# A change to a kernel

A Trainium2 kernel in raw Bass. Each change is traced through the code before it is run; then its result is given, and at the end why.

## The inputs

From the reference program:

~~~python
D_MODEL = 1024
BATCH = 1
SEQ = 256
DEPTH = 2
HEAD_DIM = 64
N_HEADS = D_MODEL // HEAD_DIM
N_HEADS_A = N_HEADS // 2
N_KV_A = N_HEADS_A // 4
N_HEADS_B = N_HEADS - N_HEADS_A
D_FF = 4 * D_MODEL
GRID_W = 64
AXIAL_THETA = 10000.0
ROPE_THETA = 500000.0
ROPE_DIM = HEAD_DIM // 4
BLOCK_Q = 128
DILATED_PATTERNS = ((128, 1), (512, 4), (2048, 16))
NORM_EPS = 1e-6
NEG_INF = -1e30
QA_W = N_HEADS_A * HEAD_DIM
KVA_W = N_KV_A * HEAD_DIM
QB_W = N_HEADS_B * HEAD_DIM
IN_W = QA_W + 2 * KVA_W + 3 * QB_W
MIX_W = QA_W + QB_W
D_A = D_MODEL // 2
HEAD_A = 64
N_HEADS_A_2 = D_A // HEAD_A
LORA_DECAY = 64
LORA_ICLR = 64
LORA_GATE = 128
N_DIR = 2
C_RWKV = 3 * D_A + N_DIR * LORA_DECAY + N_DIR * LORA_ICLR + LORA_GATE
RWKV_SPLITS = [D_A, 2 * D_A, 3 * D_A, 3 * D_A + N_DIR * LORA_DECAY,
               3 * D_A + N_DIR * LORA_DECAY + N_DIR * LORA_ICLR]
DECAY_SCALE = math.exp(-0.5)
GN_EPS = 64e-5
HEAD_B = 64
D_B = D_MODEL // 2
N_HEADS_B_2 = D_B // (2 * HEAD_B)
def setup_inputs(seed=0):
    out = dict(first_inputs(seed))
    for name, value in second_inputs(seed + 1).items():
        if name != "x":
            out[name + "_2"] = value
    return out
def setup_inputs(seed=0):
    import zlib
    import numpy as np
    out = dict(_drawn_inputs(seed))
    spreads = {}
    factors = {'q_norm': 4.014,
     'k_norm': 4.505,
     'out_norm_b': 2.768,
     'norm_ffn1_2': 4.372,
     'ln_x_g_2': 23.565,
     'ln_x_b_2': 21.74,
     'q_gain_2': 8.0,
     'k_gain_2': 8.0,
     'subln_g_2': 15.478,
     'norm_ffn2_2': 5.373}
    for name, (base, spread) in spreads.items():
        noise = np.random.default_rng([zlib.crc32(name.encode()), seed]).standard_normal(out[name].shape)
        drawn = base * np.exp(spread * noise) if base else spread * noise
        out[name] = __import__('jax').numpy.asarray(drawn.astype(out[name].dtype))
    for name, factor in factors.items():
        out[name] = (out[name] * factor).astype(out[name].dtype)
    return out
~~~

## The kernel

This version passes the check below. Parts that the changes do not touch are left out, as marked.

~~~python
from contextlib import ExitStack
import concourse.bass as bass
from concourse import mybir
F32 = mybir.dt.float32
ALU = mybir.AluOpType
ACT = mybir.ActivationFunctionType
AX = mybir.AxisListType
P = 128
S = 256
D = 1024
DT = D // P
NORM_EPS = 1e-6
BANK = 512
SLOT = 4096
class Core:
    def __init__(self, nc, ctx):
        self.nc = nc
        self.psum = ctx.enter_context(nc.psum_tensor("psum", [P, 8, BANK], F32))
# ... lines 19 to 27 left out
    def sem(self, name):
        s = self.nc.alloc_semaphore(name)
        self.used.append(s)
        return s
# ... lines 32 to 47 left out
def in_pairs(eng, n_chunks, first_slot, chunk, unrolled=0, after=0):
    pairs = n_chunks // 2
    begin, looped = after // 2, max(pairs - unrolled - after // 2, 0)
    def one(c, turn, place):
        chunk(c, turn, (first_slot + place) % 2)
# ... lines 53 to 62 left out
class Stream:
    def __init__(self, core, name, n_chunks, load, tiles, act_chunk, dve_chunk, first_slot=0, unrolled=0):
        self.core, self.n_chunks, self.load, self.tiles = core, n_chunks, load, tiles
# ... lines 66 to 75 left out
    def issue(self, sp, c, slot):
        for dst, src in self.load(c, slot):
            sp.dma_start(dst, src).then_inc(self.landed[slot], 16)
# ... lines 79 to 83 left out
    def run(self, then=None, squares=None, opening=None):
        core, n_tiles = self.core, self.n_tiles
# ... lines 86 to 90 left out
        with core.nc.Block() as block:
            @block.sync
            def _(sp):
                def chunk(c, turn, slot):
                    sp.wait_ge(ready[slot], n_tiles * (turn + 1))
                    self.issue(sp, c, slot)
                in_pairs(sp, *shape, chunk, self.unrolled, after=2)
                if then is not None:
                    for c in range(2):
                        slot = (then.first_slot + c) % 2
                        sp.wait_ge(ready[slot], n_tiles * (uses(slot) + 1))
                        then.issue(sp, c, slot)
            @block.tensor
            def _(pe):
# ... lines 105 to 110 left out
                def chunk(c, turn, slot):
                    pe.wait_ge(landed[slot], 16 * self.n_loads * (turn + 1))
                    pe.wait_ge(evacuated[slot], turn + 1)
                    for bank, products in zip(self.banks(slot), self.tiles(slot)):
                        for k, (lhsT, rhs) in enumerate(products):
                            last = pe.matmul(bank, lhsT, rhs, start=(k == 0), stop=(k == len(products) - 1))
# ... lines 117 to 119 left out
            def _(act):
# ... lines 121 to 124 left out
                def chunk(c, turn, slot):
                    self.act_chunk(act, c, turn, slot, self.banks(slot),
                                   lambda j: act.wait_ge(ready[slot], n_tiles * (turn + 1) + j + 1), act_done[slot])
# ... lines 128 to 130 left out
            def _(dve):
# ... lines 132 to 139 left out
                def chunk(c, turn, slot):
                    self.dve_chunk(dve, c, turn, slot, self.banks(slot),
                                   lambda j: dve.wait_ge(ready[slot], n_tiles * (turn + 1) + j + 1),
                                   act_done[slot]).then_inc(evacuated[slot], 1)
                in_pairs(dve, *shape, chunk, self.unrolled)
def norm_stage(core, name, src, dst, gains, groups, summing, width, loads=None):
# ... lines 146 to 153 left out
    with nc.Block() as block:
# ... lines 155 to 182 left out
        def _(dve):
# ... lines 184 to 188 left out
            for i, g in enumerate(groups):
# ... lines 190 to 192 left out
                for t in g:
                    dve.scalar_tensor_tensor(dst[:, t, :], src[:, t, :], gains(t), root[:, i, :],
                                             ALU.mult, ALU.mult)
def open_layer(core, name, load_params, gain, first_stream):
    nc = core.nc
    landed = core.sem(f"{name}_landed")
    with nc.Block() as block:
        @block.sync
        def _(sp):
            for dst, src in load_params:
                sp.dma_start(dst, src).then_inc(landed, 16)
# ... lines 204 to 213 left out
def scaled_tiles(core, dst, n_tiles, extra=None):
    def dve_chunk(dve, c, turn, slot, banks, ready, act_done):
        for j in range(n_tiles):
            ready(j)
            last = dve.tensor_tensor(dst[:, bass.ds(c * n_tiles + j, 1), :], banks[j].unsqueeze(1),
# ... lines 219 to 223 left out
def adding(core, name, n_tiles, scale, gain=None):
    if gain is None:
        def dve_chunk(dve, c, turn, slot, banks, ready, act_done):
# ... lines 227 to 236 left out
    def dve_chunk(dve, c, turn, slot, banks, ready, act_done):
# ... lines 238 to 246 left out
        for j in range(n_tiles):
            dve.wait_ge(act_done, n_tiles * turn + j + 1)
# ... lines 249 to 252 left out
    def act_chunk(act, c, turn, slot, banks, ready, act_done):
# ... lines 254 to 258 left out
def plain_stream(core, name, weight, layer, k_tiles, n_chunks, cols, src, act_chunk=None, dve_chunk=None, **options):
# ... lines 260 to 268 left out
class Background:
    def __init__(self, core, name, first_slot, n_chunks, load, pieces):
        self.core, self.first_slot, self.load, self.pieces, self.n_chunks = core, first_slot, load, pieces, n_chunks
        self.landed = [core.sem(f"{name}_landed{s}") for s in range(2)]
        self.made, self.copied, self.scaled = (core.sem(f"{name}_{x}") for x in ("made", "copied", "scaled"))
        self.n_loads = len(load(0, 0))
        self.at = {"pe": 0, "act": 0, "pool": 0}
    def issue(self, sp, c, slot):
        for dst, src in self.load(c, slot):
            sp.dma_start(dst, src).then_inc(self.landed[slot], 16)
    def release_slot(self, sp, c):
        sp.wait_ge(self.made, max(i for i, piece in enumerate(self.pieces) if piece[0] == c - 2) + 1)
# ... lines 281 to 283 left out
    def pe(self, pe, n):
        for i in range(self.at["pe"], self.at["pe"] + n):
            c, products, _ = self.pieces[i]
# ... lines 287 to 291 left out
            products = products(slot)
            for k, (lhsT, rhs) in enumerate(products):
                last = pe.matmul(self.core.psum[:, 6 + i % 2, 0:S], lhsT, rhs, start=(k == 0),
                                 stop=(k == len(products) - 1))
            last.then_inc(self.made, 1)
        self.at["pe"] += n
    def act(self, act, n):
        for i in range(self.at["act"], self.at["act"] + n):
            act.wait_ge(self.made, i + 1)
            act.activation(self.pieces[i][2], self.core.psum[:, 6 + i % 2, 0:S], ACT.Copy).then_inc(self.copied, 1)
# ... lines 302 to 313 left out
def rope_stage(core, proj, values, k_swapped, cst):
# ... lines 315 to 324 left out
    with nc.Block() as block:
# ... lines 326 to 343 left out
        def _(act):
            for i in range(len(v_tiles)):
                act.wait_ge(turned, i + 1)
                act.activation(values[:, :, i * P:(i + 1) * P],
                               core.psum[:, 4 + i % 2, 0:S].rearrange("p (k c) -> p k c", k=2),
                               ACT.Copy).then_inc(stored, 1)
            act.wait_ge(keys_swapped, 1)
            act.activation(k_swapped[:, :], core.psum[:, 6, 0:S], ACT.Copy)
# ... lines 352 to 370 left out
def attention_stage(core, proj, values, k_swapped, yT, cst, work):
# ... lines 372 to 400 left out
    def before(h):
        return sum(is_biased(i) for i in range(h + 1))
    with nc.Block() as block:
        @block.tensor
        def _(pe):
# ... lines 406 to 413 left out
            def turn(h):
# ... lines 415 to 432 left out
            for h in range(heads + DEEP):
                if h < heads:
                    scores(h)
                if 2 <= h < heads + 2:
                    turn(h - 2)
# ... lines 438 to 440 left out
        def _(act):
            def store(h):
# ... lines 443 to 445 left out
                act.activation(probsT[:, h % 2, :, :],
                               core.psum[:, 2 + h % 2, :].rearrange("p (k q) -> p k q", k=2),
                               ACT.Copy).then_inc(stored, 1)
# ... lines 449 to 462 left out
        def _(dve):
# ... lines 464 to 467 left out
            def peak(h):
# ... lines 469 to 472 left out
                if is_biased(h):
                    dve.tensor_tensor(biased_s[:, h % DEEP, :, :], scores, cst["window"], ALU.add)\
                       .then_inc(biased, 1)
                    dve.wait_ge(biased, before(h))
# ... lines 477 to 514 left out
def first_block(core, layers, w):
    nc = core.nc
    ctx = ExitStack()
    with ctx:
# ... lines 519 to 527 left out
        core.ones = cst["ones"]
# ... lines 529 to 550 left out
        with nc.Fori(0, layers) as layer:
            def relu_scaled(dve, c, turn, slot, banks, ready, act_done):
                for j in range(4):
                    ready(j)
                    if j == 0:
                        dve.wait_ge(squared[slot], turn + 1)
# ... lines 557 to 560 left out
            def squares(act, c, turn, slot, banks, ready, act_done):
                for j in range(4):
                    if j < 3:
                        act.wait_ge(scaled[slot], 3 * turn + j + 1)
                    else:
                        act.wait_ge(up.evacuated[slot], turn + 2)
# ... lines 567 to 582 left out
            project.run(then=out, squares=[core.sq[:, t, :] for t in range(DT)])
# ... lines 584 to 590 left out
            out.run(then=up, opening=out_opening)
            up.run(then=down, squares=[core.square_sum], opening=up_opening)
# ... lines 593 to 618 left out
def second_consts():
    p = Pack()
    for name, n in (("ident", P), ("ones", P), ("head_ones", P), ("alibi", 4 * 2 * S), ("keep", 2 * 2 * P),
                    ("first_level", 2 * P), ("levels", 2 * len(LEVELS) * P), ("eye64", 64), ("chunk_run", S),
# ... lines 623 to 625 left out
def swiglu_streams(core, name, w_gate_up, w_down, layer, uT, work, gain=None):
# ... lines 627 to 636 left out
    def act_chunk(act, c, turn, slot, banks, ready, act_done):
# ... lines 638 to 640 left out
    def dve_chunk(dve, c, turn, slot, banks, ready, act_done):
        gate, sigmoid = work[:, slot, 0:2, :], work[:, slot, 2:4, :]
        up = core.sq[:, 2 * slot:2 * slot + 2, :]
        for j in range(2):
# ... lines 645 to 650 left out
            dve.wait_ge(act_done, 2 * turn + j + 1)
# ... lines 652 to 660 left out
class DiffAttention:
# ... lines 662 to 665 left out
        self.core, self.pT, self.oT, self.cst, self.par, self.b = core, pT, oT, cst, par, b
# ... lines 667 to 701 left out
        core, b = self.core, self.b
# ... lines 703 to 751 left out
    def act(self, act, k):
        core, b = self.core, self.b
# ... lines 754 to 770 left out
        if 0 <= j < self.HEADS:
            act.wait_ge(self.turned_v, j + 1)
            act.activation(b["values"][:, :, j * P:(j + 1) * P],
                           core.psum[:, 6 + j % 2, 0:S].rearrange("p (k c) -> p k c", k=2),
                           ACT.Copy).then_inc(self.stored_v, 1)
# ... lines 776 to 786 left out
        if part == 3:
# ... lines 788 to 790 left out
            act.activation(b["probsT"], core.psum[:, 6, :].rearrange("p (k q) -> p k q", k=2), ACT.Copy)\
               .then_inc(self.stored, 1)
        if part == 4:
            act.wait_ge(self.weighed, j + 1)
            act.activation(self.oT[:, j, :], core.psum[:, 7, 0:S], ACT.Copy).then_inc(self.stored, 1)
    def dve(self, dve, k):
        core, b, par, lam = self.core, self.b, self.par, self.b["lam"]
# ... lines 798 to 844 left out
def token_mixer(core, pT, mixed, mu):
    step = core.sem("shift_steps")
    n_steps = [0]
    def mix(dve, part):
        a, b = 5 * part, 5 * part + 5
        def then(ins):
            n_steps[0] += 1
            ins.then_inc(step, 1)
            dve.wait_ge(step, n_steps[0])
        dve.tensor_copy(mixed[:, a:b, 0:1], pT[:, a:b, 1:2])
        dve.tensor_copy(mixed[:, a:b, S - 1:S], pT[:, a:b, S - 2:S - 1])
        then(dve.tensor_tensor(mixed[:, a:b, 1:S - 1], pT[:, a:b, 0:S - 2], pT[:, a:b, 2:S], ALU.add))
        then(dve.scalar_tensor_tensor(mixed[:, a:b, :], mixed[:, a:b, :], 0.5, pT[:, a:b, :],
# ... lines 858 to 863 left out
def diff_projection(core, w_in, layer, pT, first_slot):
# ... lines 865 to 870 left out
    def products(j):
        return lambda s: [(slot_view(s)[:, k, j * P:(j + 1) * P], core.hT[:, k, :]) for k in range(DT)]
    return Background(core, "diff_project", first_slot, 3, load,
                      [(i // 4, products(i % 4), pT[:, DQ_TILE + i, :]) for i in range(12)])
def scan_inputs_stage(core, pT, b, cst, par, mix, beside):
# ... lines 876 to 890 left out
    with nc.Block() as block:
# ... lines 892 to 924 left out
        def _(act):
# ... lines 926 to 928 left out
            for i, (kind, g, n) in enumerate(items):
# ... lines 930 to 932 left out
                if kind == "gate":
                    act.activation(b["gate"][:, n, :], src, ACT.Copy).then_inc(lora_used, 1)
                else:
                    dst, bias = (b["decay"], par["w0"]) if kind == "decay" else (b["rate"], par["a0"])
                    act.activation(dst[:, g, n, :], src, ACT.Sigmoid, bias=bias[:, 4 * g + n:4 * g + n + 1])\
# ... lines 938 to 944 left out
        def _(dve):
            n_steps = [0]
            def then(ins):
                n_steps[0] += 1
                ins.then_inc(step, 1)
                dve.wait_ge(step, n_steps[0])
            mix(dve, 2).then_inc(mixed, 1)
            then(mix(dve, 1))
            for n in range(4):
                last = dve.tensor_scalar(b["kk"][:, n, :], pT[:, K_TILE + n, :], par["k_k"][:, n:n + 1], None, ALU.mult)
            then(last)
# ... lines 956 to 958 left out
            for g in range(2):
                for n in range(4):
                    src, dst = b["decay"][:, g, n, :], b["sum"][:, g, n, :]
                    if g == 1:
                        src, dst = src[:, ::-1], dst[:, ::-1]
                    last = dve.tensor_tensor_scan(dst, run, src, 0.0, ALU.mult, ALU.add)
            dve.wait_ge(lora_used, 16)
            for g in range(2):
                for n in range(4):
                    last = dve.tensor_scalar(b["key"][:, g, n, :], b["rate"][:, g, n, :], 1.0,
                                             par["k_a"][:, n:n + 1], ALU.subtract, ALU.mult)
            then(last)
            for g in range(2):
                last = dve.scalar_tensor_tensor(b["key"][:, g, :, :], b["key"][:, g, :, :], 1.0,
                                                pT[:, K_TILE:K_TILE + 4, :], ALU.add, ALU.mult)
            then(last)
            then(dve.tensor_tensor(core.sq[:, 4:8, :], b["key"][:, 0, :, :], b["key"][:, 1, :, :], ALU.add))
# ... lines 976 to 980 left out
            then(dve.tensor_scalar(core.root[:, 0:4, :], core.root[:, 0:4, :], 1e-12, None, ALU.max))
            then(dve.reciprocal(core.root[:, 0:4, :], core.root[:, 0:4, :]))
# ... lines 983 to 988 left out
def scan_operands_stage(core, pT, b, cst, beside):
    nc = core.nc
    exped = core.sem("operands_exped")
    step = core.sem("operands_steps")
    fed = core.sem("operands_ready")
    turned = core.sem("operands_turned")
    stored = core.sem("operands_stored")
    a_t, r_t = b["ar"][:, 0], b["ar"][:, 1]
    jobs = []
    for tt in range(2):
        jobs.append((lambda n: pT[:, V_TILE + n, :], tt, b["v_tok"][:, tt, :], 0))
    for i, (src, dst) in enumerate(((a_t, b["rx"]), (b["rate"], b["b_tok"]), (b["key"], b["k_tok"]))):
        for g in range(2):
            for tt in range(2):
                out = dst[:, tt, g, :, 0:64] if i == 0 else dst[:, tt, g, :]
                jobs.append((lambda n, s=src, g=g: s[:, g, n, :], tt, out, (1, 5, 7)[i] + g))
    pieces_at = {0: 1, 2: 2, 6: 1, 8: 1, 12: 1}
    BANKS = 6
    with nc.Block() as block:
        @block.gpsimd
        def _(pool):
            beside.pool(pool, 6)
        @block.scalar
        def _(act):
            for g in range(2):
                act.activation(b["decay"][:, g], b["decay"][:, g], ACT.Exp, scale=-DECAY_SCALE).then_inc(exped, 1)
                act.activation(b["incl"][:, g], b["sum"][:, g], ACT.Exp, scale=-DECAY_SCALE).then_inc(exped, 1)
                act.wait_ge(exped, 3 * g + 2)
                act.activation(b["sum"][:, g], b["sum"][:, g], ACT.Exp, scale=DECAY_SCALE).then_inc(exped, 1)
            for i, (_, _, out, _) in enumerate(jobs):
                beside.act(act, pieces_at.get(i, 0))
                if i % 2:
                    act.wait_ge(turned, i + 1)
                    bank = core.psum[:, i % BANKS, :]
                    if len(out.shape) == 3:
                        bank = bank.rearrange("p (h c) -> p h c", c=64)
                    act.activation(out, bank, ACT.Copy).then_inc(stored, 1)
        @block.vector
        def _(dve):
            neg = -1.0
            for g in range(2):
                dve.wait_ge(exped, 3 * g + 1)
                dve.scalar_tensor_tensor(a_t[:, g], b["decay"][:, g], neg, b["kk"][:, :, :], ALU.mult, ALU.mult)\
                   .then_inc(fed, 1)
            for g in range(2):
                dve.wait_ge(exped, 3 * g + 2)
                dve.tensor_tensor(r_t[:, g], b["incl"][:, g], pT[:, R_TILE:R_TILE + 4, :], ALU.mult).then_inc(fed, 1)
                end = CH - 1 if g == 0 else 0
                dve.tensor_copy(b["whole"][:, g], b["incl"][:, g].rearrange("p n (c t) -> p n c t", t=CH)[:, :, :, end])
            for g in range(2):
                dve.tensor_tensor(b["rate"][:, g], b["rate"][:, g], b["kk"][:, :, :], ALU.mult).then_inc(step, 1)
                dve.wait_ge(exped, 3 * g + 3)
                dve.wait_ge(step, g + 1)
                dve.tensor_tensor(b["rate"][:, g], b["rate"][:, g], b["sum"][:, g], ALU.mult).then_inc(fed, 1)
            for g in range(2):
                dve.tensor_tensor(b["key"][:, g], b["key"][:, g], b["sum"][:, g], ALU.mult).then_inc(fed, 1)
            for i, (_, _, out, _) in enumerate(jobs):
                if i % 2 == 0:
                    dve.wait_ge(turned, i + 1)
                    bank = core.psum[:, i % BANKS, :]
                    if len(out.shape) == 3:
                        bank = bank.rearrange("p (h c) -> p h c", c=64)
                    dve.tensor_copy(out, bank).then_inc(step, 1)
        @block.tensor
        def _(pe):
            for i, (src, tt, out, needs) in enumerate(jobs):
                beside.pe(pe, pieces_at.get(i, 0))
                if needs:
                    pe.wait_ge(fed, needs)
                if i >= BANKS:
                    if i % 2:
                        pe.wait_ge(stored, (i - BANKS) // 2 + 1)
                    else:
                        pe.wait_ge(step, 2 + (i - BANKS) // 2 + 1)
                for n in range(4):
                    last = pe.transpose(core.psum[:, i % BANKS, n * P:(n + 1) * P], src(n)[:, tt * P:(tt + 1) * P],
                                        cst["ident"])
                last.then_inc(turned, 1)
def chunk_stage(core, b, cst, bufs, diff):
    nc = core.nc
    made = core.sem("chunk_made")
    act_took = core.sem("chunk_act_took")
# ... lines 1071 to 1087 stand in the diff
    plain_joins = [s for s in steps if s.startswith("join")][:-1]
    rounds = [(tt, j) for tt in range(2) for j in range(2)]
# ... lines 1090 to 1095 stand in the diff
        return ap.unsqueeze(1).broadcast_to([ap.shape[0], n, ap.shape[1]])
    def gh(g):
        return core.psum[:, 3 * g:3 * g + 2, 0:S].rearrange("p c (n w v) -> p c n w v", n=2, w=2)
    with nc.Block() as block:
        @block.tensor
        def _(pe):
            def head(q, j):
                return 2 * j + q // 2, slice(64 * (q % 2), 64 * (q % 2) + 64), 4 * j + q
            def product(left, tt, j, g, q, bank):
                n, half, _ = head(q, j)
                cols = slice(tt * P, (tt + 1) * P)
                return pe.matmul(core.psum[:, bank, (q // 2) * S:(q // 2 + 1) * S], left[half, g, n, cols],
                                 b["ar"][half, :, g, n, cols], start=True, stop=True)
            for rnd, (tt, j) in enumerate(rounds):
                for at, name in enumerate(steps):
                    for g in range(2):
# ... lines 1112 to 1130 stand in the diff
                        if name == "products":
                            for q in range(4):
# ... lines 1133 to 1145 stand in the diff
                                              start=True, stop=True)
                            for q in range(4):
                                last = pe.matmul(four(3 * g + 2)[:, q, :], u["Am"][int(name[7:]) % 2][:, q, :],
                                                 u["T"][:, q, :], start=True, stop=True)
                        elif name.startswith("join"):
                            if name in plain_joins:
                                for q in range(4):
                                    last = pe.matmul(four(3 * g)[:, q, :], u["TT"][:, q, :], u["W"][:, q, :],
                                                     start=True, stop=True)
                                last.then_inc(plain_made, 1)
                            for q in range(4):
                                last = pe.matmul(four(3 * g + 1)[:, q, :], u["W"][:, q, :], u["TT"][:, q, :],
                                                 start=True, stop=True)
                        elif name == "apply":
                            pe.wait_ge(weighed, 2 * rnd + g + 1)
                            for q in range(4):
                                last = pe.matmul(four(3 * g + 2)[:, q, :], u["TT"][:, q, :],
                                                 b["rx"][:, tt, g, head(q, j)[2], :], start=True, stop=True)
                        else:
                            for q in range(4):
                                n, half, h = head(q, j)
                                hc = slice(64 * h, 64 * h + 64)
                                for c in range(2):
                                    rows = slice(CH * c, CH * c + CH)
                                    pe.matmul(gh(g)[half, c, q // 2, 0, :], u["TAX"][rows, q, 0:64],
                                              b["b_tok"][rows, tt, g, hc], start=True, stop=True)
                                    pe.matmul(gh(g)[half, c, q // 2, 1, :], b["b_tok"][rows, tt, g, hc],
                                              u["TAX"][rows, q, 64:P], start=True, stop=False)
                                    pe.matmul(gh(g)[half, c, q // 2, 1, :], b["k_tok"][rows, tt, g, hc],
                                              b["v_tok"][rows, tt, hc], start=False, stop=True)
                                out = slice((q // 2) * P, (q // 2 + 1) * P)
                                pe.matmul(core.psum[half, 3 * g + 2, out], u["TAX"][:, q, 0:64], u["Ab"][:, q, 1, :],
                                          start=True, stop=True)
                                out = slice(S + (q // 2) * P, S + (q // 2 + 1) * P)
                                pe.matmul(core.psum[half, 3 * g + 2, out], u["TAX"][:, q, 64:P], u["Ab"][:, q, 1, :],
                                          start=True, stop=False)
                                last = pe.matmul(core.psum[half, 3 * g + 2, out], b["v_tok"][:, tt, hc],
                                                 u["Ak"][:, q, 1, :], start=False, stop=True)
                        last.then_inc(made, 1)
                    diff.pe(pe, rnd * len(steps) + at)
        @block.gpsimd
        def _(pool):
            for rnd in range(len(rounds)):
                for l, name in enumerate(between_steps):
# ... lines 1190 to 1209 stand in the diff
                                           ACT.Copy).then_inc(weighed, 1)
                    diff.act(act, rnd * len(steps) + at)
        @block.vector
        def _(dve):
            n_steps = [0]
            def then(ins):
# ... lines 1216 to 1225 stand in the diff
                        u = bufs[g]
                        if name in plain_joins:
                            dve.wait_ge(plain_made, count(plain_joins, name, rnd, g))
                            dve.tensor_tensor(u["T"][:, :, :], four(3 * g), u["T"][:, :, :], ALU.add)\
                               .then_inc(plain_took, 1)
                        dve.wait_ge(made, count(steps, name, rnd, g))
                        if name == "products":
                            for parity in range(2):
                                last = dve.tensor_tensor(
                                    u["TT"][:, parity:4:2, :],
                                    core.psum[:, 3 * g + parity, :].rearrange("p (h w t) -> p h w t", h=2, w=2)[:, :, 0, :],
# ... lines 1237 to 1245 stand in the diff
                            decay = b["whole"][:, g, 2 * j:2 * j + 2, 2 * tt:2 * tt + 2].rearrange("p n c -> p c n")
                            eye = cst["eye64"].unsqueeze(1).unsqueeze(1).broadcast_to([P, 2, 2, 64])
                            dve.tensor_tensor(gt, gh(g)[:, :, :, 0, :], eye, ALU.add)
# ... lines 1249 to 1267 stand in the diff
    begun = core.sem("state_begun")
    passed = core.sem("state_passed")
    out_made = core.sem("outputs_made")
    step = core.sem("state_steps")
    for_mean = core.sem("outputs_summed_in")
    mean_made = core.sem("outputs_mean")
    var_made = core.sem("outputs_variance")
    rooted = core.sem("outputs_rooted")
    order = (range(NCH), range(NCH - 1, -1, -1))
    y = core.sq[:, 0:4, :]
    yc = core.sq[:, 4:8, :]
    y2 = core.root[:, 0:4, :]
    rt = core.root[:, 4:8, :]
    def bank4(first):
        return core.psum[:, first:first + 2, :].rearrange("p a (b t) -> p (a b) t", b=2)
    with nc.Block() as block:
        @block.sync
        def _(sp):
            for c in range(2):
                gates.issue(sp, c, (gates.first_slot + c) % 2)
            for c in range(2, gates.n_chunks):
                gates.reload(sp, c)
            for c in range(2):
                gates.release_slot(sp, gates.n_chunks + c)
                next_stream.issue(sp, c, (next_stream.first_slot + c) % 2)
        @block.gpsimd
        def _(pool):
            gates.pool(pool, N_GATES)
        @block.tensor
        def _(pe):
            for i in range(1, NCH - 1):
                pe.wait_ge(begun, 2 * i)
                for g in range(2):
                    ch = order[g][i]
                    for n in range(4):
                        for half in (slice(0, 64), slice(64, P)):
                            last = pe.matmul(core.psum[half, 4 + i % 2, (4 * g + n) * 64:(4 * g + n + 1) * 64],
                                             b["G"][half, g, ch, n, :], b["state"][half, g, ch, n, :],
                                             start=True, stop=True)
                last.then_inc(passed, 1)
            pe.wait_ge(begun, 2 * (NCH - 1))
            for n in range(4):
                for half in (slice(0, 64), slice(64, P)):
                    for ch in range(NCH):
                        dirs = [g for g in range(2) if ch != order[g][0]]
                        for g in dirs:
                            at = (n % 2) * S + ch * CH
                            last = pe.matmul(core.psum[half, n // 2, at:at + CH], b["state"][half, g, ch, n, :],
                                             b["ar"][half, 1, g, n, ch * CH:(ch + 1) * CH],
                                             start=(g == dirs[0]), stop=(g == dirs[-1]))
            last.then_inc(out_made, 1)
            for turn, (src, first, sem) in enumerate(((y, 2, mean_made), (y2, 4, var_made))):
                gates.pe(pe, 2 - turn)
                pe.wait_ge(for_mean, turn + 1)
                for n in range(4):
                    last = pe.matmul(core.psum[:, first + n // 2, (n % 2) * S:(n % 2 + 1) * S], cst["head_ones"],
                                     src[:, n, :], start=True, stop=True)
                last.then_inc(sem, 1)
            gates.pe(pe, N_GATES - 3)
        @block.scalar
        def _(act):
            gates.act(act, 3)
            act.wait_ge(var_made, 1)
            act.activation(rt, bank4(4), ACT.Sqrt, bias=core.eps[:, 1:2], scale=1.0 / HD).then_inc(rooted, 1)
            gates.act(act, N_GATES - 3)
            for i in range(0, N_GATES, 4):
                act.wait_ge(gates.scaled, i + 4)
                tiles = b["gates"][i // DT][:, i % DT:i % DT + 4, :]
                act.activation(tiles, tiles, ACT.Sigmoid)
        @block.vector
        def _(dve):
            n_steps = [0]
            def then(ins):
                n_steps[0] += 1
                ins.then_inc(step, 1)
                dve.wait_ge(step, n_steps[0])
            for g in range(2):
                dve.tensor_copy(b["state"][:, g, order[g][1]], b["H"][:, g, order[g][0]]).then_inc(begun, 1)
            for i in range(1, NCH - 1):
                dve.wait_ge(passed, i)
                for g in range(2):
# ... lines 1349 to 1352 left out
                    then(dve.tensor_tensor(new, raw, decay, ALU.mult))
                    dve.tensor_tensor(new, new, b["H"][:, g, ch], ALU.add).then_inc(begun, 1)
            then(dve.tensor_tensor(y, b["local"][0], b["local"][1], ALU.add))
# ... lines 1356 to 1359 left out
            then(dve.scalar_tensor_tensor(yc, bank4(2), -1.0 / HD, y, ALU.mult, ALU.add))
            dve.tensor_tensor(y2, yc, yc, ALU.mult).then_inc(for_mean, 1)
            dve.wait_ge(rooted, 1)
            then(dve.reciprocal(rt, rt))
            then(dve.tensor_tensor(yc, yc, rt, ALU.mult))
# ... lines 1365 to 1367 left out
            then(last)
            then(dve.tensor_tensor(yc, yc, b["bonus"][:, :, :], ALU.add))
            dve.tensor_tensor(oT, yc, b["gate"][:, :, :], ALU.mult)
N_GATES = 2 * DT
def gate_products(core, w_in, layer, gates):
# ... lines 1373 to 1378 left out
    def products(j):
        return lambda s: [(slot_view(s)[:, k, j * P:(j + 1) * P], core.hT[:, k, :]) for k in range(DT)]
    return Background(core, "gates", 0, N_GATES // 4, load,
                      [(i // 4, products(i % 4), gates[i // DT][:, i % DT, :]) for i in range(N_GATES)])
def merge_stream(core, layer, w, oaT, obT, gates, mergedT, tmp):
# ... lines 1384 to 1392 left out
    def dve_chunk(dve, c, turn, slot, banks, ready, act_done):
# ... lines 1394 to 1404 left out
def second_block(core, layers, w):
    nc = core.nc
    ctx = ExitStack()
    with ctx:
# ... lines 1409 to 1416 left out
        core.ones = cst["ones"]
# ... lines 1418 to 1421 left out
        b = {"decay": eight(hidden[:, 0:8, :]), "sum": eight(hidden[:, 8:16, :]), "incl": eight(hidden[:, 16:24, :]),
             "rate": sb("rate", [P, 2, 4, S]), "key": sb("key", [P, 2, 4, S]), "ar": sb("ar", [P, 2, 2, 4, S]),
# ... lines 1424 to 1429 left out
        b["gates"] = (b["key"][:].rearrange("p g n t -> p (g n) t"),
                      b["k_tok"][:].rearrange("p k g (a t) -> p (k g a) t", t=S))
        b["local"] = (pT[:, 8:12, :], b["kk"][:, :, :])
# ... lines 1433 to 1447 left out
        bufs = []
        for g in range(2):
# ... lines 1450 to 1453 left out
            u = {k: cut(1024).rearrange("p (h w t) -> p h w t", h=4, w=2) for k in ("Ab", "Ak")}
            u |= {k: cut(512).rearrange("p (h t) -> p h t", h=4) for k in ("T", "TT", "W")}
            u["Am"] = [cut(512).rearrange("p (h t) -> p h t", h=4), spare[:, g, :, :]]
            u["TAX"] = u["W"]
            bufs.append(u)
# ... lines 1459 to 1464 left out
        with nc.Fori(0, layers) as layer:
# ... lines 1466 to 1484 left out
            ffn1_up.run(then=ffn1_down, squares=[core.sq[:, t, :] for t in range(DT)])
            ffn1_down.run(then=project, opening=ffn1_opening)
            project.run(then=diff_project, squares=[core.square_sum])
            scan_inputs_stage(core, pT, b, cst, par, mix, diff_project)
            scan_operands_stage(core, pT, b, cst, diff_project)
            chunk_stage(core, b, cst, bufs, DiffAttention(core, pT, obT, cst, par, att))
            state_stage(core, b, cst, par, oaT[:, :, :], gates, merge)
            merge.run(then=out)
            out.run(then=ffn2_up, opening=out_opening)
            ffn2_up.run(then=ffn2_down, squares=[core.square_sum])
# ... lines 1495 to 1501 left out
def _first_constants():
# ... lines 1503 to 1529 left out
    count = sum(((away % d == 0) & (abs(away) <= w // 2)).astype(int) for w, d in ((128, 1), (512, 4), (2048, 16)))
    bias = np.where(count > 0, np.log(np.maximum(count, 1)), -1e30)
    put("window", bias.reshape(2, P, S).transpose(1, 0, 2).reshape(P, 2 * S))
    return out
def _second_constants():
# ... lines 1535 to 1548 left out
    put("keep", np.concatenate([same & (s < u), same & (s <= u), same & (s > u), same & (s >= u)], 1))
    joins = lambda m: (s // (2 * m) == u // (2 * m)) & (u // m == s // m + 1)
    put("first_level", np.concatenate([joins(1), joins(1).T], 1))
# ... lines 1552 to 1563 left out
def _arrays(i):
# ... lines 1565 to 1573 left out
    flat = lambda a: a.reshape(layers, -1)
    lambdas = s("diff_lambda")[:, [0, 2, 1, 3], :].swapaxes(1, 2)
    second = dict(norm_ffn1=ft(s("norm_ffn1")), norm_mix=ft(s("norm_mix")), norm_ffn2=ft(s("norm_ffn2")),
                  mu=ft(s("rwkv_mu")), w0=ft(flat(s("decay_w0"))), a0=ft(flat(s("iclr_a0"))), k_k=ft(s("k_k")),
                  k_a=ft(s("k_a")), r_k=ft(flat(s("r_k"))), ln_g=ft(s("ln_x_g")), ln_b=ft(s("ln_x_b")),
# ... lines 1579 to 1590 left out
        core = Core(nc, ctx)
        core.second_consts = ctx.enter_context(nc.sbuf_tensor("second_constants", [P, second_consts().width], F32))
        core.second_landed = nc.alloc_semaphore("second_constants_landed")
# ... lines 1594 to 1613 left out
~~~

## The check

Each version is built for the chip and then run in the instruction-level simulator with its race detector on. The run must end, and the outputs must be finite and agree with the reference within bounds. A version can fail by a data race, a semaphore race, a deadlock, NaN or inf, wrong values, a read of memory that it has not written, or a refusal by the build. The simulator fills memory that was never written with NaN and refuses most reads of bytes that still belong to an earlier tile. The race detector takes semaphore waits and drains, with what follows from them, as order. Queue order serves between TensorE's matmuls and transposes, except in the row-tile case below; on another engine it does not order a compute instruction's write after an earlier compute instruction's read, whatever the distance. It also counts as data races, when nothing orders them, two engines on one PSUM bank and 32-partition quadrant, reads included; two matmuls from different row tiles of one tiling mode into one bank and quadrant; and two Pool instructions in which different Q7 cores both read or both write the same 16 partitions, the cores being counted from each operand's start partition. A wait on an engine's compute instruction covers its earlier compute instructions. Most reads of SBUF or PSUM bytes last written under another tensor's name are refused, padding included.

## Change 1, to the kernel above

~~~diff
--- before.py
+++ after.py
@@ -1071,17 +1071,18 @@
     dve_took = core.sem("chunk_dve_took")
     step = core.sem("chunk_steps")
     kept = core.sem("chunk_products_kept")
+    chunk_masked = core.sem("chunk_products_in_chunk")
     weighed = core.sem("chunk_values_weighed")
     masked = core.sem("chunk_masked")
     plain_made = core.sem("chunk_plain_made")
     plain_took = core.sem("chunk_plain_took")
     NL = len(LEVELS)
-    steps = ["products", "turn", "keys"]
+    steps = ["products", "turn"]
     for l in range(NL):
         steps += [f"between{l}", f"join{l}"]
     steps += ["apply", "close"]
-    by_act = [s for s in steps if s in ("turn", "apply") or s.startswith("between")]
-    by_dve = [s for s in steps if s in ("products", "keys", "close") or s.startswith("join")]
+    by_act = [s for s in steps if s in ("turn", "apply", "close") or s.startswith("between")]
+    by_dve = [s for s in steps if s in ("products", "close") or s.startswith("join")]
     def count(of, name, rnd, g):
         return 2 * (len(of) * rnd + of.index(name)) + g + 1
     between_steps = [s for s in steps if s.startswith("between")]
@@ -1090,6 +1091,9 @@
     keep = cst["keep"].rearrange("p (g w t) -> p g w t", g=2, w=2)
     first_level = cst["first_level"].rearrange("p (g t) -> p g t", g=2)
     levels = cst["levels"].rearrange("p (g l t) -> p g l t", g=2, l=NL)
+    def keep_products(act, dst, bank, parity):
+        return act.activation(dst[:, parity:4:2, :, :].rearrange("p h w t -> p h (w t)"),
+                              core.psum[:, bank, :].rearrange("p (h x) -> p h x", h=2), ACT.Copy)
     def four(bank):
         return core.psum[:, bank, :].rearrange("p (h t) -> p h t", h=4)
     def bc(ap, n):
@@ -1112,19 +1116,20 @@
                         u = bufs[g]
                         if at:
                             before = steps[at - 1]
-                            if before in by_act and name != "keys":
+                            if before in by_act:
                                 pe.wait_ge(act_took, count(by_act, before, rnd, g))
-                            if name == "keys":
-                                pass
-                            elif name == "between0":
-                                pe.wait_ge(act_took, count(by_act, "turn", rnd, g))
-                            elif before in plain_joins:
+                            if before in plain_joins:
                                 pe.wait_ge(plain_took, count(plain_joins, before, rnd, g))
                             elif before in by_dve:
                                 pe.wait_ge(dve_took, count(by_dve, before, rnd, g))
-                            if name.startswith("join"):
+                            if name == "turn":
+                                pe.wait_ge(kept, 4 * rnd + g + 1)
+                            elif name == "join0":
+                                pe.wait_ge(kept, 4 * rnd + g + 3)
+                            elif name.startswith("join"):
                                 pe.wait_ge(dve_took, count(by_dve, steps[at - 2], rnd, g))
                         elif rnd:
+                            pe.wait_ge(act_took, count(by_act, "close", rnd - 1, g))
                             pe.wait_ge(dve_took, count(by_dve, "close", rnd - 1, g))
                         if name.startswith("between"):
                             pe.wait_ge(masked, count(between_steps, name, rnd, g))
@@ -1133,13 +1138,12 @@
                                 last = product(b["rate"], tt, j, g, q, 3 * g + q % 2)
                         elif name == "turn":
                             for q in range(4):
+                                product(b["key"], tt, j, g, q, 3 * g + q % 2)
+                            for q in range(4):
                                 last = pe.transpose(four(3 * g + 2)[:, q, :], u["TT"][:, q, :], cst["ident"])
-                        elif name == "keys":
-                            pe.wait_ge(kept, 2 * rnd + g + 1)
-                            for q in range(4):
-                                last = product(b["key"], tt, j, g, q, 3 * g + q % 2)
                         elif name.startswith("between"):
                             if name == between_steps[-1]:
+                                pe.wait_ge(chunk_masked, 2 * (2 * rnd + 1) + g + 1)
                                 for q in range(4):
                                     pe.matmul(core.psum[:, 3 * g, q * 64:(q + 1) * 64], u["Ak"][:, q, 0, :],
                                               b["v_tok"][:, tt, 64 * head(q, j)[2]:64 * head(q, j)[2] + 64],
@@ -1190,20 +1194,44 @@
                     for g in range(2):
                         u = bufs[g]
                         if l == 0:
-                            pool.wait_ge(kept, 2 * rnd + g + 1)
+                            pool.wait_ge(kept, 4 * rnd + g + 1)
                         if l >= 2:
                             pool.wait_ge(made, count(steps, between_steps[l - 2], rnd, g))
                         pool.tensor_tensor(u["Am"][l % 2][:, :, :], u["Ab"][:, :, 0, :], bc(levels[:, g, l, :], 4),
                                            ALU.mult).then_inc(masked, 1)
+                    for g in range(2):
+                        u = bufs[g]
+                        if l == 1:
+                            pool.tensor_tensor(u["Ab"][:, :, 1, :], u["Ab"][:, :, 1, :], bc(keep[:, g, 1, :], 4),
+                                               ALU.mult).then_inc(chunk_masked, 1)
+                        if l == 2:
+                            pool.wait_ge(kept, 4 * rnd + g + 3)
+                            flat = u["Ak"][:, :, :, :].rearrange("p h w t -> p h (w t)")
+                            pool.tensor_tensor(flat, flat, bc(keep[:, g, :, :].rearrange("p w t -> p (w t)"), 4),
+                                               ALU.mult).then_inc(chunk_masked, 1)
         @block.scalar
         def _(act):
             for rnd, (tt, j) in enumerate(rounds):
                 for at, name in enumerate(steps):
-                    for g in range(2) if name in by_act else ():
+                    for g in range(2) if name in by_act or name == "products" else ():
                         u = bufs[g]
                         act.wait_ge(made, count(steps, name, rnd, g))
+                        if name == "products":
+                            for parity in range(2):
+                                last = keep_products(act, u["Ab"], 3 * g + parity, parity)
+                            last.then_inc(kept, 1)
+                            continue
+                        if name == "close":
+                            act.activation(b["local"][g][:, 2 * j:2 * j + 2, tt * P:(tt + 1) * P],
+                                           core.psum[:, 3 * g + 2, S:2 * S].rearrange("p (n t) -> p n t", n=2),
+                                           ACT.Copy).then_inc(act_took, 1)
+                            continue
                         to = {"turn": u["T"], "apply": u["TAX"]}.get(name, u["W"])
                         act.activation(to[:, :, :], four(3 * g + 2), ACT.Copy).then_inc(act_took, 1)
+                        if name == "turn":
+                            for parity in range(2):
+                                last = keep_products(act, u["Ak"], 3 * g + parity, parity)
+                            last.then_inc(kept, 1)
                         if name == between_steps[-1]:
                             act.activation(b["rx"][:, tt, g, 4 * j:4 * j + 4, 64:P],
                                            core.psum[:, 3 * g, 0:S].rearrange("p (h c) -> p h c", h=4),
@@ -1216,10 +1244,6 @@
                 n_steps[0] += 1
                 ins.then_inc(step, 1)
                 dve.wait_ge(step, n_steps[0])
-            def keep_products(dst, g, bank, parity):
-                return dve.tensor_tensor(dst[:, parity:4:2, :, :].rearrange("p h w t -> p h (w t)"),
-                                         core.psum[:, bank, :].rearrange("p (h x) -> p h x", h=2),
-                                         bc(keep[:, g, :, :].rearrange("p w t -> p (w t)"), 2), ALU.mult)
             for rnd, (tt, j) in enumerate(rounds):
                 for at, name in enumerate(steps):
                     for g in range(2) if name in by_dve else ():
@@ -1237,9 +1261,6 @@
                                     bc(first_level[:, g, :], 2), ALU.mult)
                             then(last)
                             last = dve.tensor_tensor(u["TT"][:, :, :], u["TT"][:, :, :], bc(cst["ident"], 4), ALU.add)
-                        elif name == "keys":
-                            for parity in range(2):
-                                last = keep_products(u["Ak"], g, 3 * g + parity, parity)
                         elif name == "close":
                             gt = b["G"][:, g, 2 * tt:2 * tt + 2, 2 * j:2 * j + 2, :]
                             ht = b["H"][:, g, 2 * tt:2 * tt + 2, 2 * j:2 * j + 2, :]
@@ -1249,19 +1270,11 @@
                             dve.tensor_tensor(ht, gh(g)[:, :, :, 1, :],
                                               decay.unsqueeze(3).broadcast_to([P, 2, 2, 64]), ALU.mult)
                             r = b["ar"][:, 1, g, 2 * j:2 * j + 2, tt * P:(tt + 1) * P]
-                            dve.tensor_tensor(r, core.psum[:, 3 * g + 2, 0:S].rearrange("p (n t) -> p n t", n=2),
+                            last = dve.tensor_tensor(r, core.psum[:, 3 * g + 2, 0:S].rearrange("p (n t) -> p n t", n=2),
                                               r, ALU.add)
-                            last = dve.tensor_copy(b["local"][g][:, 2 * j:2 * j + 2, tt * P:(tt + 1) * P],
-                                                   core.psum[:, 3 * g + 2, S:2 * S].rearrange(
-                                                       "p (n t) -> p n t", n=2))
                         else:
                             last = dve.tensor_tensor(u["TT"][:, :, :], four(3 * g + 1), u["TT"][:, :, :], ALU.add)
                         last.then_inc(dve_took, 1)
-                    if name == "products":
-                        for g in range(2):
-                            for parity in range(2):
-                                last = keep_products(bufs[g]["Ab"], g, 3 * g + parity, parity)
-                            last.then_inc(kept, 1)
                     diff.dve(dve, rnd * len(steps) + at)
 def state_stage(core, b, cst, par, oT, gates, next_stream):
     nc = core.nc
~~~

### Trace

1. Hunks in order.
 - A semaphore `chunk_masked` is added. `steps` loses "keys". "close" joins `by_act` and stays in `by_dve`.
 - `keep_products` becomes an ACT copy of a whole PSUM bank into `Ab` or `Ak`, with no mask.
 - PE waits: "turn" waits `kept` 4*rnd+g+1, `join0` waits `kept` 4*rnd+g+3, and a new round also waits ACT's close.
 - PE "turn" now also makes the key products in banks 3g and 3g+1. The last between waits `chunk_masked`.
 - Pool: the `kept` count changes. In-place masks are added on `Ab[:, :, 1, :]` (l=1) and on all of `Ak` (l=2).
 - ACT: "products" copies banks 3g and 3g+1 to `Ab`, "close" copies half of bank 3g+2 to `b["local"]`, and "turn" copies banks 3g and 3g+1 to `Ak`.
 - DVE loses its `keep_products` calls and its `local` copy.

2. `kept` counts. ACT increments it at products for g=0,1 and at turn for g=0,1, so 4 per round.
 - Round 0: products give 1, 2 and turn gives 3, 4. Round 1 gives 5 to 8, and round 3 ends at 16.
 - Waits: turn asks 4*rnd+g+1 (1, 2 in round 0; 13, 14 in round 3). `join0` and Pool l=2 ask 4*rnd+g+3 (3, 4; 15, 16).
 - The numbers match. One engine makes all increments in order.

3. `chunk_masked` counts. Pool adds 2 at l=1 and 2 at l=2.
 - The PE wait is `2 * (2 * rnd + 1) + g + 1`, which is 3, 4 in round 0, 7, 8 in round 1 and 15, 16 in round 3. Each is the `Ak` mask of group g.
 - The wait also covers the earlier `Ab` mask of that round, so "close" reads both masked.
 - It needs l=1 and l=2 to exist. `LEVELS` is not printed. The second `Am` buffer and `if l >= 2` fit several levels.

4. Does removing the mask from `Ab[:, :, 0, :]` change values? Its printed consumer is Pool's product with `levels`. The levels array's construction is left out, so whether it lies wholly inside the kept triangle is not shown. `joins(m)` pairs blocks of one 2m group, which suggests that it does. `Ab[:, :, 1, :]`, `Ak[..., 0]` and `Ak[..., 1]` are masked by Pool before use.

5. PE overwrites in "turn". The key products write banks 3g and 3g+1 after the `products` readers.
 - ACT's reader is covered by `pe.wait_ge(kept, 4 * rnd + g + 1)`. DVE's reader is covered by `pe.wait_ge(dve_took, count(by_dve, before, rnd, g))`, since before is "products".
 - The transpose reads `TT`, which the same `dve_took` covers.
 - In `join0`, bank 3g is rewritten after `kept` 4*rnd+g+3, which is ACT's `Ak` copy. This closes.

6. Who reads banks 3g and 3g+1 after step "products"? In round 0, g=0, PE writes banks 0 and 1 and raises `made` to 1.
 - ACT: `act.wait_ge(made, count(steps, name, rnd, g))`, then `keep_products(act, u["Ab"], 3 * g + parity, parity)`, which reads all 512 columns of bank 0, then bank 1, on all 128 partitions.
 - DVE: `dve.wait_ge(made, count(steps, name, rnd, g))`, then for parity 0 and 1 it reads `core.psum[:, 3 * g + parity, :]`, the w=0 half of bank 0, then bank 1.
 - Both waits are for the same value, 1. Is there any edge between the two engines? ACT waits nothing from DVE before its copy. DVE waits nothing from ACT before its read: `plain_made` is for joins only. The `then` waits on DVE's own `step`.
 - The two reads therefore start together on the same bank and the same four quadrants. The Trainium skill's PSUM page says that a ScalarE read beside a VectorE read on one bank and quadrant raises a collision, whatever the columns. The check counts reads too.
 - The removed code had one engine, DVE, do both reads of these banks, its `keep_products` following its `TT` reads. This move breaks that.

7. Could prior ACT work delay ACT until DVE has ended? In round 0 ACT has nothing printed ahead of its first `made` wait. Delay would be no order for the detector in any case, since between these two engines only waits and drains, with what follows from them, count.

8. "close". PE writes both halves of bank 3g+2 and raises `made`.
 - ACT, after that count, reads `core.psum[:, 3 * g + 2, S:2 * S]`. DVE, after the same count, reads `core.psum[:, 3 * g + 2, 0:S]`.
 - The columns are disjoint but the bank and quadrants are one. DVE first reads the `gh(g)` banks 3g and 3g+1, and no wait follows that. This is a second unordered pair.

9. "turn" on ACT reads bank 3g+2, then banks 3g and 3g+1, all after `made`. DVE's next read of group g's banks is at `join0`, after `plain_made`. PE issues `join0` after `kept` 4*rnd+g+3. Ordered.

10. Round change. PE products of rnd+1 wait ACT's close and DVE's close. ACT overwrites `Ab` after `made` of those products.
 - Pool's last reads of `Ab` precede `masked`, which the last between waited on, and PE's reads at close precede `made`. Ordered by transitivity.
 - The Pool masks are in place in SBUF, with 128 partitions starting at 0 on every operand, so each core keeps its own 16. Pool operands are SBUF only, and legal.

11. Weighing. Counts, overwrites and masks hold. The fault met first is at round 0 "products": ACT and DVE both read banks 0 and 1 on the same `made` value with no edge, and it recurs for banks 3 and 4 and at every "close". It needs no rare schedule. The forecast is a data race in the form of a PSUM bank conflict, ahead of any value comparison.

Verdict before the run: it fails with a data race (chance of passing: 4 in 100).

### Result

The version failed with a data race.

~~~text
PsumBankConflict: PSUM bank conflict (core 0): Activation READ(psum) and the earlier DVE READ(psum) both use PSUM bank 0, partitions 0-31, and nothing orders them: the earlier instruction is DVE instruction #672 and engine Activation is only synchronized with DVE instructions through #671.
Prior Instruction I-5050 : DVE TensorTensor wait:S[chunk_made]>=1 out=[dt.float32@weight_slot0_set+2560:[[4096, 128], [256, 2], [1, 128]]] in=[dt.float32@psum_set:[[4096, 128], [256, 2], [1, 128]], dt.float32@second_constants_set+2944:[[4804, 128], [0, 2], [1, 128]]] op=AluOpType.mult 
Current Instruction I-4758 : ACT Activation wait:S[chunk_made]>=1 out=[dt.float32@weight_slot0_set:[[4096, 128], [512, 2], [1, 256]]] in=[dt.float32@psum_set:[[4096, 128], [1, 512]], 0, 1, 0] func=ActivationFunctionType.Copy 
~~~

## Trying a fix

Step 6 found this: I-5050 is DVE's `TT` read and I-4758 ACT's `Ab` copy, both waiting only `chunk_made` >= 1 on bank 0; ACT is synchronized through DVE #671, not #672. Both pairs, step 8's included, need an edge; DVE waiting on ACT reuses existing counts.

~~~diff
--- before.py
+++ after.py
@@ -1255,4 +1255,5 @@
                         dve.wait_ge(made, count(steps, name, rnd, g))
                         if name == "products":
+                            dve.wait_ge(kept, 4 * rnd + g + 1)
                             for parity in range(2):
                                 last = dve.tensor_tensor(
@@ -1270,4 +1271,5 @@
                             dve.tensor_tensor(ht, gh(g)[:, :, :, 1, :],
                                               decay.unsqueeze(3).broadcast_to([P, 2, 2, 64]), ALU.mult)
+                            dve.wait_ge(act_took, count(by_act, "close", rnd, g))
                             r = b["ar"][:, 1, g, 2 * j:2 * j + 2, tt * P:(tt + 1) * P]
                             last = dve.tensor_tensor(r, core.psum[:, 3 * g + 2, 0:S].rearrange("p (n t) -> p n t", n=2),
~~~

DVE now reads each shared bank only after ACT's copy has raised `kept` or `act_took`. Those counts are the ones PE already uses, and ACT's copies wait only for `made`, so no printed cycle arises. Later increments follow the counted ones on ACT. The remaining risks are left out of print: the `levels` support without the old mask, and `DiffAttention`, which now gets fewer turns because `steps` is shorter. A pass is likely. Chance of passing: 80 in 100.

The patched version passed the check.

The pass confirms that DVE's two waits on ACT leave no reported conflict; the version was not run on a chip. It cures the fault and keeps every move of the change. It gives up the overlap of DVE's `TT` read on one bank with ACT's copy of the other, since `kept` follows both. No run tested the "close" wait alone. PE uses the "close" count only up to `rnd - 1`, so the last round's is DVE's alone.

## Why change 1 failed

The rule is that two engines may not be on one PSUM bank and quadrant at once, reads included. It stands in the check's text and in the Trainium skill's PSUM page. Before the change DVE made both reads at "products" and both at "close", so no second engine read these banks beside it at those steps.

A chip is harmed when the two reads overlap: the same page measured ScalarE reads against VectorE reads with an error on 20 of 20 executes, readers mostly getting wrong data.

The trace in hindsight. The forecast was right, and step 6 decided it. Step 7 rightly refused to count delay as order.

The counts recompute: `kept` ends at 16, and the `chunk_masked` waits are 3, 4 up to 15, 16.

Step 8's second pair at "close" stands in the failing code, but that run stopped before it. The patched version orders it too, with `dve.wait_ge(act_took, count(by_act, "close", rnd, g))`.

Steps 3 and 4 rested on the unprinted `LEVELS` and levels array. The patched version puts no `keep` mask back on `Ab[:, :, 0, :]` and its values are within bounds, which supports dropping that mask.

To carry over. When a PSUM access moves from one engine to another, list every other engine that reads or writes that bank in the same 32-partition quadrants. Each such pair must be ordered by waits or drains, with what follows from them, even for two reads and for disjoint columns. A shared wait on the producer does not order the two.
